# A change to a kernel

A Trainium2 kernel in Tile. Each change is traced through the code before it is run; then its result is given, and at the end why.

## The inputs

From the reference program:

~~~python
D_MODEL = 1024
BATCH = 1
SEQ = 256
DEPTH = 2
HEAD_DIM = 64
NSA_HEADS = 8
NSA_KV_HEADS = 2
NSA_GROUP = NSA_HEADS // NSA_KV_HEADS
MOBA_HEADS = 8
MIX_WIDTH = (NSA_HEADS + MOBA_HEADS) * HEAD_DIM
ROT_DIM = HEAD_DIM // 4
ROPE_THETA = 500000.0
CMP_LEN = 32
CMP_STRIDE = 16
CMP_HIDDEN = 256
SLC_BLOCK = 64
SLC_TOPN = 16
WINDOW = 512
MOBA_BLOCK = 256
MOBA_TOPK = 3
Q_BLOCK = 128
SLC_CHUNK = 128
MOBA_CHUNK = 32
D_FF = 2816
EPS = 1e-6
NEG = -1e30
FORCE_BONUS = 1e4
NSA_Q_COLS = NSA_HEADS * HEAD_DIM
NSA_KV_COLS = 3 * 2 * NSA_KV_HEADS * HEAD_DIM
NSA_GATE_COLS = NSA_HEADS * 3
MOBA_COLS = 3 * MOBA_HEADS * HEAD_DIM
IN_COLS = NSA_Q_COLS + NSA_KV_COLS + NSA_GATE_COLS + MOBA_COLS
RW_HEADS = 8
RW_HEAD_DIM = 64
RW_WIDTH = RW_HEADS * RW_HEAD_DIM
RW_DECAY_RANK = 64
RW_ICLR_RANK = 64
RW_GATE_RANK = 128
RW_COLS = 3 * RW_WIDTH + RW_DECAY_RANK + RW_ICLR_RANK + RW_GATE_RANK
RW_GN_EPS = 64e-5
RET_HEADS = 4
RET_QK_DIM = 64
RET_V_DIM = 128
RET_CHUNK = 128
def setup_inputs(seed=0):
    out = dict(first_inputs(seed))
    for name, value in second_inputs(seed + 1).items():
        if name != "x":
            out[name + "_2"] = value
    return out
def setup_inputs(seed=0):
    import zlib
    import numpy as np
    out = dict(_drawn_inputs(seed))
    spreads = {}
    factors = {'norm_ffn1': 3.579,
     'norm_mix': 4.318,
     'pos_ck': 8.0,
     'norm_ffn2': 4.128,
     'rw_w_up_2': 8.0,
     'rw_a0_2': 6.018,
     'rw_k_k_2': 4.867,
     'rw_k_a_2': 4.236,
     'rw_lnx_g_2': 5.402,
     'rw_lnx_b_2': 8.0,
     'sg_ln_g_2': 6.443,
     'sg_ln_b_2': 23.897,
     'ffn_conv_b_2': 4.942,
     'sg_b_2': 3.03}
    for name, (base, spread) in spreads.items():
        noise = np.random.default_rng([zlib.crc32(name.encode()), seed]).standard_normal(out[name].shape)
        drawn = base * np.exp(spread * noise) if base else spread * noise
        out[name] = __import__('jax').numpy.asarray(drawn.astype(out[name].dtype))
    for name, factor in factors.items():
        out[name] = (out[name] * factor).astype(out[name].dtype)
    return out
~~~

## The kernel

This version passes the check below. Parts that the changes do not touch are left out, as marked.

~~~python
import math
from contextlib import ExitStack
import numpy as np
import concourse.bass as bass
import concourse.tile as tile
from concourse import mybir
F32 = mybir.dt.float32
F32R = mybir.dt.float32r
BF16 = mybir.dt.bfloat16
U32 = mybir.dt.uint32
AF = mybir.ActivationFunctionType
ALU = mybir.AluOpType
AX = mybir.AxisListType
P = 128
D = 1024
S = 256
NT = 2
# ... lines 18 to 26 left out
def constants():
    f = np.float32
    c = {}
    i = np.arange(P)
    c["ident"] = np.eye(P)
    c["cmask"] = np.concatenate([np.zeros((P, P)), np.where(i[None, :] > i[:, None], NEG, 0.0)], 1)
    n = np.arange(16)
    t = np.arange(S).reshape(NT, P)
    ok = (16 * n[None, None] + 31 <= t[:, :, None]) & (n < 15)
    c["cneg"] = np.where(ok, 0.0, NEG).transpose(1, 0, 2).reshape(P, -1)
    c["c01"] = ok.astype(f).transpose(1, 0, 2).reshape(P, -1)
    c["bmask"] = (i[:, None] // 16 == np.arange(8)[None]).astype(f)
    def rope(inv):
        ang = np.arange(S, dtype=f)[:, None] * inv[None].astype(f)
        co, si = np.cos(ang), np.sin(ang)
        full = np.concatenate([co, co, -si, si], 1)
        return full.reshape(NT, P, -1).transpose(1, 0, 2).reshape(P, -1)
    c["rope1"] = rope(np.power(f(500000.0), -(np.arange(0, 16, 2, dtype=f) / f(16))))
    c["rope2"] = rope(f(1.0) / np.power(f(10000.0), np.linspace(0.0, 1.0, 32, dtype=f)))
    lg = np.log(1.0 - 2.0 ** (-5.0 - np.arange(4)))
    diff = i[None, :] - i[:, None]
    dec = np.where(diff[:, None] >= 0, np.exp(np.maximum(diff, 0)[:, None] * lg[None, :, None]), 0.0)
    c["rdec"] = (0.125 * dec).reshape(P, -1)
    c["rkdec"] = 0.125 * np.exp((127.0 - i)[:, None] * lg[None])
    qd = np.exp((i + 1.0)[None] * lg[:, None])
    c["rqdec"] = np.stack([np.repeat(qd[2 * a : 2 * a + 2], 64, axis=0) for a in range(2)], 1).reshape(P, -1)
    c["tri"] = -EM05 * ((i[:, None] <= i[None]).astype(f) - (i[:, None] <= 63))
    c["fcol"] = -EM05 * np.stack([i >= 64, i <= 63], 1)
    incl = (i[:, None] <= i[None]).astype(f)
# ... lines 56 to 61 stand in the diff
        o += v.shape[1]
        cols.append(v.astype(f))
    return np.ascontiguousarray(np.concatenate(cols, 1)), off
CST, COFF = constants()
UNIT = np.zeros((P, 16, 32), np.float32)
for _c in range(16):
    UNIT[:64, _c, _c] = 1.0
    UNIT[64:, _c, _c + 16] = 1.0
def lay_out(inputs):
    a = {k: np.asarray(v) for k, v in inputs.items()}
    out = {}
    out["cst"] = CST
    out["unit"] = UNIT.reshape(P, 512)
    out["x"] = a["x"].reshape(S, D)
    gs = [a[n][l].reshape(KD, P).T for n in NORMS for l in range(DEPTH)]
    out["gains"] = np.concatenate(gs, 1)
    out["pos"] = np.concatenate(
        [a[n][l].reshape(16, P).T for l in range(DEPTH) for n in ("pos_ck", "pos_cv")], 1
    )
    conv = np.concatenate([a["ffn_conv_w_2"], a["ffn_conv_b_2"][:, None]], 1)
# ... lines 82 to 84 left out
    out["rows"] = np.concatenate(
# ... lines 86 to 91 left out
    return {k: np.ascontiguousarray(v) for k, v in out.items()}
class Meter:
    def __init__(self):
        self.t = dict.fromkeys(("PE", "DVE", "ACT", "POOL", "SP"), 0.0)
        self.data, self.used, self.slot, self.cut, self.rings, self.last, self.func = {}, {}, {}, {}, {}, 0.0, None
# ... lines 97 to 101 left out
    def key(self, ap):
        name = ap.tensor.name
        div = self.cut.get(name)
        return name if div is None else (name, ap.offset // div % 2)
    def of(self, aps):
        return max((self.data.get(self.key(a), 0.0) for a in aps), default=0.0)
    def add(self, eng, op, args, kw):
        aps = [a for a in list(args) + list(kw.values()) if hasattr(a, "tensor") and hasattr(a, "free_size")]
        out = [a for a in (args[0] if args else kw.get("out"), kw.get("accum_out")) if a is not None]
        ins = [a for a in aps if all(a is not o for o in out)]
        start = max([self.t[eng]] + [self.data.get(self.key(a), 0.0) + 0.1 for a in ins]
                    + [self.slot.get(a.tensor.name, 0.0) for a in out])
        n = out[0].free_size()
        if op == "dma_start":
            self.t[eng] = start + (1.0 if eng == "POOL" else 0.05)
# ... lines 117 to 124 stand in the diff
                cost = (0.02 if op == "copy" else 0.06) + n * 0.00092
                func = args[2] if len(args) > 2 else None
                if func not in (None, AF.Copy, AF.Identity, AF.Square, self.func):
                    if (self.func, func) not in ((AF.Tanh, AF.Sigmoid), (AF.Sigmoid, AF.Tanh)):
                        cost += 1.3
                    self.func = func
            elif ALU.pow in args:
                cost = 0.3 + 0.16 * n
            else:
                cost = 0.04 + n * (0.0009 if op == "memset" else 0.0023)
            end = start + cost
            self.t[eng] = end
        for a in aps:
            name = a.tensor.name
            self.used[name] = max(self.used.get(name, 0.0), end)
        for a in out:
            k = self.key(a)
            self.data[k] = max(self.data.get(k, 0.0), end)
        if eng != "PE":
            self.last = max(self.last, end)
class Metered:
    def __init__(self, engine, name, meter):
        self.engine, self.name, self.meter = engine, name, meter
    def __getattr__(self, op):
        f = getattr(self.engine, op)
        def call(*args, **kw):
            self.meter.add(self.name, op, args, kw)
            return f(*args, **kw)
# ... lines 153 to 166 left out
NRAW, NSPLIT, AHEAD, PACE = 5, 6, 3, 1.0
class Builder:
    def __init__(self, tc, ctx, A, out):
        self.tc, self.A, self.out = tc, A, out
        self.meter = Meter()
        nc = self.nc = Engines(tc.nc, self.meter)
        self.cp = ctx.enter_context(tc.tile_pool(name="cp", bufs=1))
        self.wp = ctx.enter_context(tc.tile_pool(name="wp", bufs=NRAW))
        self.up = ctx.enter_context(tc.tile_pool(name="up", bufs=5))
# ... lines 176 to 182 left out
    def constants(self):
        nc, A = self.nc, self.A
# ... lines 185 to 187 left out
        self.ident = self.cp.tile([P, P], F32, name="ident")
# ... lines 189 to 192 left out
        for b in range(2):
            c = slice(b * 512, (b + 1) * 512)
            nc.sync.dma_start(self.x[0][:, c], A["x"][0:P, c])
            if b == 0:
                nc.scalar.dma_start(self.ident, A["cst"][:, 0:P])
                nc.scalar.dma_start(self.gains, A["gains"])
        nc.sync.dma_start(self.x[1], A["x"][P:2 * P])
        nc.vector.memset(self.mh, -0.5)
        nc.scalar.copy(self.small("warm", 8, 1), self.mh)
        nc.gpsimd.memset(self.dbd, 0.0)
        def rest():
            yield lambda: self.take_next >= 4
            nc.scalar.dma_start(self.cst, A["cst"][:, P:])
        self.begin(rest(), 0)
    def begin(self, gen, rank=0):
        self.tasks.append(Task(gen, rank))
        self.tasks.sort(key=lambda x: x.rank)
    def step(self, task):
        self.meter.last = self.meter.t["PE"]
# ... lines 212 to 216 left out
        if y is None:
            task.ready = self.meter.last + 0.1
        elif callable(y):
# ... lines 220 to 252 left out
    def c(self, name):
        o, n = COFF[name]
        return self.cst[:, o - P:o - P + n]
    def u(self, name, dt=F32, n=512):
        t = self.up.tile([P, n], dt, tag="u", bufs=NUNIT, name=name)
        return t
    def ps(self, name, tag="px"):
        bufs = 4 if tag == "px" else 2
        t = self.pp.tile([P, 512], F32, tag=tag, bufs=bufs, name=name)
        self.meter.new(t, tag, bufs)
        return t
    def small(self, name, n, bufs=4):
        return self.sp.tile([P, n], F32, tag=f"{name}", bufs=bufs, name=name)
    def bcast(self, ap, n):
        return bass.AP(tensor=ap.tensor, offset=ap.offset, ap=[[0, P], [1, n]])
    def row(self, l, name, n=512, o=0):
# ... lines 269 to 271 left out
    def fetch(self, freed, pace=BIG):
        nc = self.nc
        while True:
            did = False
            if self.dma_next < len(self.plan) and self.dma_next < self.split_next + NRAW:
                ap, k, n = self.plan[self.dma_next]
                raw = self.wp.tile([P, 1024], F32, tag="raw", bufs=NRAW, name="raw")
# ... lines 279 to 285 left out
            if (i < self.dma_next and i < self.take_next + AHEAD and i < freed + NSPLIT
                    and max(m["DVE"], m["ACT"]) < m["PE"] + pace):
                _, k, n = self.plan[i]
                m = k * n
                raw = self.raws.pop(i)
                h = self.wp.tile([P, 1024], F32R, tag="wh", bufs=NSPLIT, name="wh")
                lo = self.wp.tile([P, 1024], F32R, tag="wl", bufs=NSPLIT, name="wl")
# ... lines 293 to 312 left out
        per = max(1, 1024 // n)
# ... lines 314 to 326 left out
    def proj(self, xT, kn, n, evac, tag="ps", head=False):
        ps = [self.ps(f"pj{t}", tag) for t in range(NT)]
        per = max(1, 1024 // n)
        first = min(NSPLIT - 1, kn // per) if head else 1
# ... lines 331 to 333 left out
        while k0 < kn:
# ... lines 335 to 351 left out
            k0, first = k, 1
    def accum(self, hT, kn, after, scale=1.0, tail=NSPLIT - 1):
# ... lines 354 to 358 left out
                acc[t] = [self.ps(f"acc{t}{b}", ("ps", "pq")[t]) for b in range(2)]
# ... lines 360 to 395 left out
    def mean_sq(self, t):
        ss = self.small("ss", 2)
        for b in range(2):
            yield from self.have(t, b)
            self.nc.scalar.activation(self.u("junk", BF16), self.half(t, b), AF.Square, scale=1.0 / 32,
                                      accum_out=ss[:, b:b + 1])
        v, r = self.small("xv", 1), self.small("xr", 1, 6)
        self.nc.gpsimd.tensor_scalar(v, ss[:, 0:1], ss[:, 1:2], EPS, ALU.add, ALU.add)
# ... lines 404 to 412 left out
    def norm(self, t, gi, scaled=False):
        nc = self.nc
        F = "p (k f) -> p k f"
        diag = self.ident
        if scaled:
            r = yield from self.mean_sq(t)
            yield
            diag = self.u("diag", F32, P)
            nc.vector.tensor_scalar(diag, self.ident, r, None, ALU.mult)
            yield
        xg = []
        for i in range(2):
            yield from self.have(t, i)
            pt = self.ps("pt")
            for k in range(4):
                c = slice(k * P, (k + 1) * P)
                if scaled:
                    nc.tensor.matmul(pt[:, c], self.half(t, i)[:, c], diag, start=True, stop=True)
                else:
                    nc.tensor.transpose(pt[:, c], self.half(t, i)[:, c], diag)
            g = self.gains[:, gi * KD + i * 4:gi * KD + i * 4 + 4, None].to_broadcast([P, 4, P])
            xg.append(self.u("xg").rearrange(F, f=P))
            nc.vector.tensor_tensor(xg[i], pt.rearrange(F, f=P), g, ALU.mult)
            nc.scalar.copy(self.xh[:, i * 4:i * 4 + 4, t], xg[i])
        for i in range(2):
            c = slice(i * 4, i * 4 + 4)
            nc.vector.tensor_tensor(self.xl[:, c, t], xg[i], self.xh[:, c, t].bitcast(F32), ALU.subtract)
        self.ready_xT[t] = True
        if not scaled:
            yield
            self.rstd[t] = yield from self.mean_sq(t)
# ... lines 444 to 446 left out
    def turned(self, name, src, m=512):
        pt = self.ps("pt")
        for k in range(m // P):
            self.nc.tensor.transpose(pt[:, k * P:(k + 1) * P], src[:, k * P:(k + 1) * P], self.ident)
        h, lo = self.u(name + "h", F32R), self.u(name + "l", F32R)
        self.nc.scalar.copy(h[:, :m], pt[:, :m])
        yield
        self.nc.vector.tensor_tensor(lo[:, :m], pt[:, :m], h[:, :m].bitcast(F32), ALU.subtract)
        v = "p (k f) -> p k f"
        return h.rearrange(v, f=P), lo.rearrange(v, f=P)
# ... lines 457 to 461 left out
    def ffn(self, after):
        nc = self.nc
        hT = {}
        def turn(h, s, t, n):
            yield [h]
            hT[s // 512, t] = yield from self.turned("hT", h, n)
        for s in range(0, DFF, 512):
# ... lines 469 to 473 left out
            def up(t, p):
                h = self.u("h")
                nc.vector.scalar_tensor_tensor(h[:, :n], p[:, :n], self.rstd[t], sg[t][:, :n], ALU.mult, ALU.mult)
                self.begin(turn(h, s, t, n))
            self.proj(self.xT, KD, n, gate, "ps", s == 0)
            self.proj(self.xT, KD, n, up, "pq")
        def get(k, t):
            self.need(lambda: (k // 4, t) in hT)
            h, lo = hT[k // 4, t]
            return h[:, k % 4], lo[:, k % 4]
        self.accum(get, DFF // P, after, 0.5)
    def residual(self, t, b, acc, scale=1.0):
        xv = self.half(t, b)
        if scale == 1.0:
            self.nc.vector.tensor_tensor(xv, acc, xv, ALU.add)
        else:
            self.nc.vector.scalar_tensor_tensor(xv, acc, scale, xv, ALU.mult, ALU.add)
        self.halves[t] = b + 1
    def rope(self, v, t, name, nh, dim):
        nc = self.nc
        half = dim // 2
        r = self.c(name)[:, t * 2 * dim:(t + 1) * 2 * dim]
        def tab(o, n):
            return r[:, None, o:o + n].to_broadcast([P, nh, n])
        a = self.u("ropa")[:, :nh * dim].rearrange("p (h d) -> p h d", d=dim)
        b = self.u("ropb")[:, :nh * dim].rearrange("p (h d) -> p h d", d=dim)
        nc.vector.tensor_tensor(a, v[:, :, :dim], tab(0, dim), ALU.mult)
        nc.vector.tensor_tensor(b[:, :, :half], v[:, :, half:dim], tab(dim, half), ALU.mult)
        nc.vector.tensor_tensor(b[:, :, half:], v[:, :, :half], tab(dim + half, half), ALU.mult)
        nc.vector.tensor_tensor(v[:, :, :dim], a, b, ALU.add)
    def transpose4(self, name, src):
        pt = self.ps("pt")
        for k in range(4):
            self.nc.tensor.transpose(pt[:, k * P:(k + 1) * P], src[:, k * P:(k + 1) * P], self.ident)
# ... lines 508 to 542 stand in the diff
                    mn = self.small("mn", 2, 6)
                    for e in range(2):
                        c = slice(e * w, (e + 1) * w)
                        nc.vector.tensor_tensor_reduce(sm[:, c], ps[:, c], mask, op0=ALU.add, op1=ALU.min, scale=-0.125,
# ... lines 547 to 562 stand in the diff
            self.proj_plan(self.A["w_in"][l], 0, KD, c0, n)
        self.accum_plan(self.A["w_out"][l], 0, KD)
    def mixer1(self, l, after):
        nc, A = self.nc, self.A
        H64 = "p (h d) -> p h d"
        def group(name, n=512, m=None, then=None):
            r = []
            def evac(t, ps):
                r.append(self.u(name))
                nc.scalar.activation(r[t][:, :m or n], ps[:, :m or n], AF.Copy, scale=self.rstd[t])
                if then is not None:
# ... lines 574 to 597 stand in the diff
                yield [cds[t]]
# ... lines 599 to 675 stand in the diff
            self.rope(km[t].rearrange(H64, d=64), t, "rope1", 8, 16)
        qm = group("qm")
        for t in range(NT):
            self.rope(qm[t].rearrange(H64, d=64), t, "rope1", 8, 16)
        vm = group("vm")
        qmT, kmT = [], []
        def moba():
            yield lambda: (0, 1) in oT
            for t in range(NT):
# ... lines 685 to 719 stand in the diff
            h, lo = oT[k // 4, t]
# ... lines 721 to 728 stand in the diff
            self.wc.append(c)
    def compress(self, l, cT, kc_out, vc_out):
        nc, A = self.nc, self.A
        wk = self.u("wk")[:, :256].rearrange("p (a z d) -> p a z d", a=2, z=2)
        wv = self.u("wv")[:, :128].rearrange("p (a d) -> p a d", a=2)
# ... lines 734 to 761 stand in the diff
        for a in range(2):
            nc.tensor.matmul(pk[:, 0:32], wk[:, a].rearrange("p z d -> p (z d)"), hid[0][:, a], start=a == 0, stop=a == 1)
        for a in range(2):
            nc.tensor.matmul(pk[:, 64:128], hid[1][:, a], wv[:, a], start=a == 0, stop=a == 1)
        kc = self.u("kc")[:, :64].rearrange("p (g z n) -> p g z n", g=2, z=2)
        nc.gpsimd.memset(kc, 0.0)
        for z in range(2):
            nc.vector.tensor_copy(kc[z * 64:(z + 1) * 64, :, z], pk[z * 64:(z + 1) * 64, 0:32].rearrange("p (g n) -> p g n", g=2))
        vc = self.u("vc")
        nc.vector.tensor_tensor(vc.rearrange("p (h d) -> p h d", d=64), pk[:, None, 64:128].to_broadcast([P, 8, 64]),
                                self.c("bmask")[:, :, None].to_broadcast([P, 8, 64]), ALU.mult)
# ... lines 773 to 782 stand in the diff
                nc.tensor.matmul(sc[:, p * 32:(p + 1) * 32], qT[t][:, p], kc[0][:, p // 2].rearrange("p z n -> p (z n)"),
                                 start=True, stop=True)
            s = self.u("cs")[:, :P].rearrange(HN, n=16)
            neg = self.c("cneg")[:, None, t * 16:(t + 1) * 16].to_broadcast([P, 8, 16])
            one = self.c("c01")[:, None, t * 16:(t + 1) * 16].to_broadcast([P, 8, 16])
            nc.vector.scalar_tensor_tensor(s, sc[:, :P].rearrange(HN, n=16), 0.125, neg, ALU.mult, ALU.add)
            m = self.small("cm", 16, 2)
            nc.vector.tensor_reduce(m[:, :8], s, AX.X, ALU.max)
            nc.vector.tensor_tensor(s, s, m[:, :8, None].to_broadcast([P, 8, 16]), ALU.subtract)
            e = self.u("ce")
            ev = e[:, :P].rearrange(HN, n=16)
            nc.scalar.activation(ev, s, AF.Exp)
            nc.vector.tensor_tensor(ev, ev, one, ALU.mult)
            nc.vector.tensor_reduce(m[:, 8:16], ev, AX.X, ALU.add)
# ... lines 797 to 804 stand in the diff
            pt = self.ps("pt")
            nc.tensor.transpose(pt[:, :P], es[t][:, :P], self.ident)
            eT = self.u("eT")
            nc.scalar.copy(eT[:, :P], pt[:, :P])
# ... lines 809 to 818 stand in the diff
        yield
        for b in range(2):
            xv = self.half(t, b)
            self.nc.vector.scalar_tensor_tensor(xv, xv, r, g[b], ALU.mult, ALU.mult)
    def gain_row(self, name):
        g = [self.u("grow") for _ in range(2)]
        for b in range(2):
            self.nc.sync.dma_start(g[b], self.bcast(self.A[name][b * 512:(b + 1) * 512], 512))
        return g
    def conv_plan(self, l):
        w = self.A["ffn_w_up_2"][l]
        for f0 in range(0, DFF // P, 2):
# ... lines 831 to 833 left out
        self.accum_plan(self.A["ffn_w_down_2"][l], 0, DFF // P)
    def conv_ffn(self, l, after):
        nc, A = self.nc, self.A
        cv = self.u("conv")[:, :176].rearrange("p (k j) -> p k j", j=4)
        nc.sync.dma_start(cv, A["conv"][l].rearrange("p (k j) -> p k j", j=4))
        nk = DFF // P
        hT = {}
        for f0 in range(0, nk, 2):
            tags = ("ps", "pq") if f0 % 4 else ("px", "px")
            ps = {(half, f): self.ps("cf", tags[half]) for half in range(2) for f in range(2)}
            for k0 in (0, 4):
                for half in range(2):
# ... lines 846 to 848 left out
                    for f in range(2):
                        c = slice(f * P, (f + 1) * P)
                        for k in range(4):
                            self.mm3(ps[half, f][:, :S], wh[:, k, c], wl[:, k, c],
# ... lines 853 to 857 left out
            for f in range(2):
                self.begin(self.conv_gate(f0 + f, [ps[half, f] for half in range(2)], cv, hT))
        def get(k, t):
            self.need(lambda: k in hT)
            return [hT[k][:, o + t * P:o + (t + 1) * P] for o in (0, S)]
        self.accum(get, nk, after)
    def conv_gate(self, k, ps, cv, hT):
        nc = self.nc
        cs = self.u("cs")
        for half in range(2):
            pr = cv[:, half * (DFF // P) + k]
            o, c = ps[half][:, :S], cs[:, half * S:(half + 1) * S]
            nc.scalar.activation(c, o, AF.Identity, scale=pr[:, 2:3], bias=pr[:, 3:4])
        yield
        for half in range(2):
            pr = cv[:, half * (DFF // P) + k]
            o, c = ps[half][:, :S], cs[:, half * S:(half + 1) * S]
            nc.vector.scalar_tensor_tensor(c[:, 1:], o[:, :-1], pr[:, 1:2], c[:, 1:], ALU.mult, ALU.add)
            nc.vector.scalar_tensor_tensor(c[:, 2:], o[:, :-2], pr[:, 0:1], c[:, 2:], ALU.mult, ALU.add)
        yield
        nc.scalar.activation(cs[:, :S], cs[:, :S], AF.Silu)
        yield
        nc.vector.tensor_tensor(cs[:, :S], cs[:, :S], cs[:, S:], ALU.mult)
        h = self.u("h", F32R)
        nc.scalar.copy(h[:, :S], cs[:, :S])
        yield
        nc.vector.tensor_tensor(h[:, S:], cs[:, :S], h[:, :S].bitcast(F32), ALU.subtract)
        hT[k] = h
    def scaled(self, name, ps, t, n=512, func=AF.Copy):
# ... lines 887 to 889 left out
    def mixer2_plan(self, l):
        w_in, w_b = self.A["w_in_2"][l], self.A["w_branch_2"][l]
        def cols(c0, n=512):
            self.proj_plan(w_in, 0, KD, c0, n)
        def branch(b):
            for hf in range(2):
                self.proj_plan(w_b[b], 0, 4, hf * 512, 512)
# ... lines 897 to 903 left out
        self.accum_plan(self.A["w_out_2"][l], 0, KD)
    def shifted_mix(self, l, st, name, c0, n, eng):
# ... lines 906 to 916 left out
        def mix():
            for t in range(NT):
                yield [prev[t]]
                eng.tensor_tensor(prev[t][:, :n], prev[t][:, :n], p[t][:, :n], ALU.subtract)
                eng.tensor_tensor(prev[t][:, :n], prev[t][:, :n], mu[:, :n], ALU.mult)
                eng.tensor_tensor(p[t][:, :n], p[t][:, :n], prev[t][:, :n], ALU.add)
            yield
            st[name] = p
        self.begin(mix(), 0)
    def mixer2(self, l, after):
        nc, A = self.nc, self.A
# ... lines 928 to 941 left out
        def group(name, func=AF.Copy):
            r = []
            self.proj(self.xT, KD, 512, lambda t, ps: r.append(self.scaled(name, ps, t, 512, func)))
            return r
# ... lines 946 to 952 left out
        def branch(b, hf):
            def get(kk, t):
                self.need(lambda: (b, t) in yT)
                h, lo = yT[b, t]
# ... lines 957 to 965 left out
        GT = {}
# ... lines 967 to 977 left out
        def get(kk, t):
            self.need(lambda: (kk // 4, t) in GT)
            h, lo = GT[kk // 4, t]
            return h[:, kk % 4], lo[:, kk % 4]
        self.accum(get, KD, after, 1.0, 4)
    def retention(self, qk, rv, rg, done):
        nc = self.nc
        F = "p (k f) -> p k f"
# ... lines 986 to 988 left out
        kd = self.u("kd")
# ... lines 990 to 1004 left out
        qs = self.u("qs")[:, :256].rearrange(F, f=P)
        nc.vector.tensor_tensor(qs, qkT[1][:, 0:2], self.c("rqdec").rearrange(F, f=P), ALU.mult)
        yield
        for t in range(NT):
# ... lines 1009 to 1022 left out
            for par in range(2):
                p = self.ps("py")
# ... lines 1025 to 1032 left out
                for j in range(2):
                    h = 2 * j + par
                    nc.scalar.activation(y[:, h * P:(h + 1) * P], p[:, j * P:(j + 1) * P], AF.Square,
                                         accum_out=ss[:, h:h + 1])
# ... lines 1037 to 1045 left out
    def gating(self, l, su, sv, done):
        nc, A = self.nc, self.A
# ... lines 1048 to 1080 left out
    def rw_init(self, l, st):
        nc, A = self.nc, self.A
# ... lines 1083 to 1095 left out
    def rw_ranks(self, l, st):
# ... lines 1097 to 1101 left out
        for t in range(NT):
            pt = self.ps("pt")
# ... lines 1104 to 1144 left out
        st.update(a=a, g=g, fs=fs, pin=pin, pinv=pinv, pex=pex)
# ... lines 1146 to 1152 left out
    def rw_keys(self, l, st):
# ... lines 1154 to 1178 left out
        kr, BT, KT, Kh = [], [], [], []
# ... lines 1180 to 1186 left out
        for t in range(NT):
            BT.append(self.transpose4("BT", bh[t]))
            x = self.up.tile([P, 4, 2, P], F32, tag="kr", name="kr")
            kr.append(x)
            pt = self.ps("pt")
# ... lines 1192 to 1195 left out
        F = "p (k f) -> p k f"
# ... lines 1197 to 1203 left out
        for t in range(NT):
            for par in range(2):
# ... lines 1206 to 1211 left out
                pv = pL.rearrange(F, f=P)
# ... lines 1213 to 1222 left out
        Lc = self.up.tile([P, 32, 32], F32, tag="kr", name="Lc")
        src = sysd.rearrange("b y s t -> (b y) s t")
        for hf in range(2):
            nc.sync.dma_start(Lc[hf * 64:hf * 64 + 64], src)
        nc.gpsimd.memset(Lc.rearrange("p s t -> p (s t)")[:, 0::33], 1.0)
        T = self.u("T").rearrange("p (c t) -> p c t", c=16)
        nc.sync.dma_start(T, self.A["unit"].rearrange("p (c t) -> p c t", c=16))
        st.update(kr=kr, BT=BT, Bh=bh, off=off, Lc=Lc, T=T)
        for t in range(NT):
            sq, kh = self.u("sq"), self.u("kh")
# ... lines 1233 to 1240 left out
        st.update(KT=KT, Kh=Kh)
    def rw_queries(self, l, st):
# ... lines 1243 to 1245 left out
        r, pin, kr = st["r"], st["pin"], st["kr"]
# ... lines 1247 to 1250 left out
        for t in range(NT):
            pt = self.ps("pt")
# ... lines 1253 to 1269 left out
    def rw_products(self, l, st):
# ... lines 1271 to 1273 left out
        kr, BT, KT, v, mrb = (st[n] for n in ("kr", "BT", "KT", "v", "m"))
# ... lines 1275 to 1296 left out
        st.update(mrb=mrb, X=X, Y=Y)
    def rw_chain(self, l, st, done):
# ... lines 1299 to 1303 left out
        kr, off, T, Lc = (st[n] for n in ("kr", "off", "T", "Lc"))
        lnx = self.row(l, "lnx_g"), self.row(l, "lnx_b")
        tmp = self.u("Tt")
# ... lines 1307 to 1330 left out
        for t in range(NT):
# ... lines 1332 to 1349 left out
            if t == 0:
# ... lines 1351 to 1358 left out
                pv = pN.rearrange("p (j f) -> p j f", f=P)
# ... lines 1360 to 1400 left out
def phase_list():
    ph = []
# ... lines 1403 to 1409 left out
def emit(tc, A, out, upto=None):
# ... lines 1411 to 1465 left out
def kernel(**inputs):
# ... lines 1467 to 1470 left out
    A = {
# ... lines 1472 to 1478 left out
~~~

## The check

Each version is built for the chip and then run in the instruction-level simulator with its race detector on. The run must end, and the outputs must be finite and agree with the reference within bounds. A version can fail by a data race, a semaphore race, a deadlock, NaN or inf, wrong values, a read of memory that it has not written, or a refusal by the build. The simulator fills memory that was never written with NaN and refuses most reads of bytes that still belong to an earlier tile. Tile gives a tile its slot at its first write; tiles of one tag take their slots in the order in which the code first writes them, while other ready work may be reordered; a deadlock over slots is found when the kernel is built.

## Change 1, to the kernel above

~~~diff
--- before.py
+++ after.py
@@ -56,6 +56,8 @@
     strict = (i[:, None] < i[None]).astype(f)
     c["mk3"] = np.concatenate([incl, strict, incl], 1)
     c["moff"] = strict * (i[:, None] // 32 < i[None] // 32)
+    j = np.arange(64)
+    c["pair"] = (i[:, None] // 64 == j[None] // 32) & (i[:, None] % 32 == j[None] % 32)
     off, cols, o = {}, [], 0
     for k, v in c.items():
         off[k] = (o, v.shape[1])
@@ -117,8 +119,14 @@
             end = start + n * out[0].partition_size() * 4e-6 / 0.35 + 2.0
         else:
             if eng == "PE":
-                f = 2 if op == "transpose" else 4 if args[2].dtype == F32 else 1
-                cost = f * max(n, args[1].free_size() if f == 4 else 0) / 2400 + 0.003
+                m = args[1].free_size()
+                if op == "transpose":
+                    cost = n / 1200
+                elif args[2].dtype == F32:
+                    cost = max(n, m) / 600 * (1.0 if m > 64 else 0.6 if m > 32 else 0.3)
+                else:
+                    cost = max(n, 2 * m) / 2400
+                cost += 0.003
             elif eng == "DVE":
                 cost = 0.07 + max(a.free_size() for a in aps) / 960
             elif eng == "ACT":
@@ -508,35 +516,45 @@
         o = self.u(name)
         self.nc.scalar.copy(o, pt)
         return o.rearrange("p (k f) -> p k f", f=P)
-    def attend(self, jobs):
+    def attend(self, jobs, place, factor, fresh):
         nc = self.nc
         sms, pes, ptss = {}, {}, {}
-        for i in range(len(jobs) + 3):
-            if i >= 3:
-                t, units = jobs[i - 3]
-                for pts, (_, v, pv, _) in zip(ptss.pop(i - 3), units):
-                    out = pv()
+        for i in range(len(jobs) + 4):
+            if i >= 4:
+                t, j, units = jobs[i - 4]
+                n = t + 1
+                pts = ptss.pop(i - 4)
+                todo = []
+                for u in range(2):
                     for e in range(2):
-                        for kb in range(t + 1):
-                            k = e * (t + 1) + kb
-                            nc.tensor.matmul(out[e], pts[:, k * P:(k + 1) * P], v(e, kb), start=kb == 0, stop=kb == t)
+                        for kb in range(n):
+                            o = place(t, 2 * j + u, e) if fresh else place(t, j, u)
+                            k = e * n + kb
+                            first = fresh and kb == 0
+                            last = kb == n - 1 and (fresh or e == 1)
+                            todo.append(((u, kb, e) if fresh else (e, kb, u), o, units[u][1](e, kb),
+                                         pts[u][:, k * P:(k + 1) * P], first, last))
+                for _, o, v, w, first, last in sorted(todo, key=lambda x: x[0]):
+                    nc.tensor.matmul(o, v, w, start=first, stop=last, skip_group_check=True)
             if 1 <= i <= len(jobs):
-                t, units = jobs[i - 1]
+                t, j, units = jobs[i - 1]
                 w = P * (t + 1)
                 pes[i - 1] = []
-                for (sm, mn), (_, _, _, sums) in zip(sms.pop(i - 1), units):
+                sums = self.small("sums", 4)
+                for u, (sm, mn) in enumerate(sms.pop(i - 1)):
                     pe = self.u("pe")
                     for e in range(2):
                         c = slice(e * w, (e + 1) * w)
                         nc.scalar.activation(pe[:, c], sm[:, c], AF.Exp, scale=-1.0, bias=mn[:, e:e + 1],
-                                             accum_out=sums()[e])
+                                             accum_out=sums[:, 2 * u + e:2 * u + e + 1])
                     pes[i - 1].append(pe)
+                pes[i - 1].append(sums)
             if i < len(jobs):
-                t, units = jobs[i]
+                t, j, units = jobs[i]
                 w = P * (t + 1)
                 mask = self.c("cmask")[:, 256 - w:256]
                 sms[i] = []
-                for score, _, _, _ in units:
+                for score, _ in units:
                     ps = self.ps("sc")
                     score(ps, w)
                     sm = self.u("sm")
@@ -547,16 +565,25 @@
                                                        scalar=BIG, accum_out=mn[:, e:e + 1])
                     sms[i].append((sm, mn))
             if 2 <= i <= len(jobs) + 1:
-                t, units = jobs[i - 2]
-                ptss[i - 2] = []
-                for pe in pes.pop(i - 2):
+                t, j, units = jobs[i - 2]
+                w = P * (t + 1)
+                *pe2, sums = pes[i - 2]
+                r = self.small("rsum", 4)
+                factor(t, j, r, sums)
+                for u, pe in enumerate(pe2):
+                    v = pe[:, :2 * w].rearrange("p (e f) -> p e f", e=2)
+                    nc.vector.tensor_tensor(v, v, r[:, 2 * u:2 * u + 2, None].to_broadcast([P, 2, w]), ALU.mult)
+            if 3 <= i <= len(jobs) + 2:
+                t, j, units = jobs[i - 3]
+                ptss[i - 3] = []
+                for pe in pes.pop(i - 3)[:2]:
                     n = 2 * (t + 1)
                     pt = self.ps("pt")
                     for k in range(n):
                         nc.tensor.transpose(pt[:, k * P:(k + 1) * P], pe[:, k * P:(k + 1) * P], self.ident)
                     pts = self.u("pts")
                     nc.scalar.copy(pts[:, :n * P], pt[:, :n * P])
-                    ptss[i - 2].append(pts)
+                    ptss[i - 3].append(pts)
             yield
     def mixer1_plan(self, l):
         for c0, n in ((512, 512), (1024, 280), (0, 512), (1816, 512), (1304, 512), (2328, 512)):
@@ -574,24 +601,24 @@
                     then(t, ps, r[t])
             self.proj(self.xT, KD, n, evac, "ps", name == "kv1")
             return r
-        cT = [self.up.tile([P, 3, S], F32, tag="kr", name="cT") for i in range(2)]
+        cT = [self.u("cT").rearrange("p (j g n) -> p j g n", j=16, g=2) for i in range(2)]
+        pos = self.small("pos", 32, 2)
+        nc.gpsimd.dma_start(pos, A["pos"][:, l * 32:(l + 1) * 32])
         for i in range(2):
-            nc.gpsimd.memset(cT[i], 0.0)
-            o = (l * 2 + i) * 16
-            pv = cT[i][:, 2, 0:32].rearrange("p (j z) -> p j z", z=2)[:, :, 0]
-            nc.gpsimd.dma_start(pv, A["pos"][:, o:o + 16])
-        cds, kds, gt = [], [], []
-        def twice(t, ps, kv):
-            cd = self.u("cd").rearrange("p (a z d) -> p a z d", z=2, d=64)
-            nc.gpsimd.tensor_copy(cd, kv[:, 0:256].rearrange(H64, d=64)[:, :, None, :].to_broadcast([P, 4, 2, 64]))
-            cds.append(cd)
+            nc.gpsimd.memset(cT[i][:, 8:16, :, 15:16], 0.0)
+        gt = []
         def gates(t, ps, kv):
             g = self.small("gate", 24, 2)
             nc.scalar.activation(g, ps[:, 256:280], AF.Sigmoid, scale=self.rstd[t])
             gt.append(g.rearrange("p (h c) -> p h c", c=3))
-        kv1 = group("kv1", then=twice)
-        kT, qT, qrT, kc, vc = [], [], [], [], []
-        o_nsa = [self.u("onsa") for t in range(NT)]
+        cds, kds = [], []
+        def twice(o, src, n):
+            nc.gpsimd.tensor_copy(o, src.rearrange(H64, d=64)[:, :, None, :].to_broadcast([P, n, 2, 64]))
+        def doubled(t, ps, kv):
+            cds.append(self.u("cd").rearrange("p (a z d) -> p a z d", z=2, d=64))
+            twice(cds[t], kv[:, 0:256], 4)
+        kv1 = group("kv1", then=doubled)
+        kc, vc, qT, kh, kl, qst = [], [], [], [], [], {}
         oT = {}
         def keys():
             for t in range(NT):
@@ -599,77 +626,102 @@
                 pt = self.ps("pt")
                 for k in range(4):
                     nc.tensor.transpose(pt[:, k * P:(k + 1) * P], cds[t][:, k].rearrange("p z d -> p (z d)"), self.ident)
-                pv = pt.rearrange("p (i g f) -> p i g f", i=2, g=2)
+                pv = pt.rearrange("p (i g n j z) -> p i z j g n", i=2, g=2, n=8, z=2)
                 for i in range(2):
-                    nc.scalar.copy(cT[i][0:64, 0:2, t * P:(t + 1) * P], pv[0:64, i])
-                    if t == 0:
-                        nc.scalar.copy(cT[i][64:128, 0:2, 0:P - 1], pv[64:128, i, :, 1:])
-                    else:
-                        nc.scalar.copy(cT[i][64:128, 0:2, P - 1:2 * P - 1], pv[64:128, i])
+                    for z in range(2):
+                        r = slice(z * 64, (z + 1) * 64)
+                        for hf in range(2):
+                            n0 = 1 if hf and t == 0 else 0
+                            o = cT[i][r, hf * 8:hf * 8 + 8, :, 8 * t + n0 - hf:8 * t + 8 - hf]
+                            at = pos[r, i * 16 + hf * 8:i * 16 + hf * 8 + 8, None, None].to_broadcast([64, 8, 2, 8 - n0])
+                            nc.vector.tensor_tensor(o, pv[r, i, z, :, :, n0:], at, ALU.add)
                 yield
             yield from self.compress(l, cT, kc, vc)
         self.begin(keys())
         kv2 = group("kv2", 280, 256, gates)
         for t in range(NT):
-            kd = self.u("kd").rearrange("p (a z d) -> p a z d", z=2, d=64)
-            for i, src in ((0, kv1[t][:, 256:384]), (1, kv2[t][:, 0:128])):
+            kds.append(self.u("kd").rearrange("p (a z d) -> p a z d", z=2, d=64))
+            for e, src in enumerate((kv1[t][:, 256:384], kv2[t][:, 0:128])):
                 self.rope(src.rearrange(H64, d=64), t, "rope1", 2, 16)
-                nc.gpsimd.tensor_copy(kd[:, 2 * i:2 * i + 2],
-                                      src.rearrange(H64, d=64)[:, :, None, :].to_broadcast([P, 2, 2, 64]))
-            kds.append(kd)
+                twice(kds[t][:, 2 * e:2 * e + 2], src, 2)
         qs = group("qn")
         def vs(e, kb, g):
             return kv1[kb][:, 384 + g * 64:448 + g * 64] if e == 0 else kv2[kb][:, 128 + g * 64:192 + g * 64]
+        def stacked(t, hf):
+            qi = self.u("qi", F32R).rearrange("p (h z d) -> p h z d", z=2, d=64)
+            q = qs[t][:, hf * 256:(hf + 1) * 256].rearrange(H64, d=64)
+            nc.scalar.copy(qi[:, :, 0], q)
+            yield
+            nc.vector.tensor_tensor(qi[:, :, 1], q, qi[:, :, 0].bitcast(F32), ALU.subtract)
+            yield
+            pt = self.ps("pt")
+            for h in range(4):
+                nc.tensor.transpose(pt[:, h * P:(h + 1) * P], qi[:, h].rearrange("p z d -> p (z d)").bitcast(F32),
+                                    self.ident)
+            o = self.u("qst", F32R)
+            nc.scalar.copy(o, pt)
+            qst[t, hf] = o.rearrange("p (h f) -> p h f", f=P)
+        def split_oT(b, t, p):
+            h, lo = self.u("oTh", F32R), self.u("oTl", F32R)
+            nc.scalar.copy(h, p)
+            yield
+            nc.vector.tensor_tensor(lo, p, h.bitcast(F32), ALU.subtract)
+            v = "p (k f) -> p k f"
+            oT[b, t] = h.rearrange(v, f=P), lo.rearrange(v, f=P)
         def nsa():
             yield lambda: vc
+            for g in range(2):
+                kh.append(self.u("kh", F32R).rearrange("p (e k f) -> p e k f", e=2, k=2))
+                kl.append(self.u("kl", F32R).rearrange("p (e k f) -> p e k f", e=2, k=2))
             for t in range(NT):
-                kT.append(self.transpose4("kT", kds[t].rearrange("p a z d -> p (a z d)")))
+                pt = self.ps("pt")
+                for k in range(4):
+                    nc.tensor.transpose(pt[:, k * P:(k + 1) * P], kds[t][:, k].rearrange("p z d -> p (z d)"), self.ident)
+                pv = pt.rearrange("p (e g f) -> p g e f", g=2, e=2)
+                for g in range(2):
+                    nc.scalar.copy(kh[g][:, :, t], pv[:, g])
                 qT.append(self.transpose4("qT", qs[t]))
                 self.rope(qs[t].rearrange(H64, d=64), t, "rope1", 8, 16)
+                for g in range(2):
+                    nc.vector.tensor_tensor(kl[g][:, :, t], pv[:, g], kh[g][:, :, t].bitcast(F32), ALU.subtract)
                 yield
             for t in range(NT):
-                qrT.append(self.transpose4("qrT", qs[t]))
-            yield
-            sums = [self.small("sums", 16) for t in range(NT)]
-            pvs = {}
-            def pv_of(t):
-                if t not in pvs:
-                    pvs[t] = [self.ps("pv", "pq") for _ in range(2)]
-                return pvs[t]
+                for hf in range(2):
+                    yield from stacked(t, hf)
+            yield
+            out = {}
+            def out_of(t):
+                if t not in out:
+                    out[t] = self.ps("pv", "pq")
+                return out[t]
             def unit(t, h):
-                g, b = h // 4, 64 * (h % 2)
+                g = h // 4
                 def score(ps, w):
-                    for kb in range(t + 1):
-                        nc.tensor.matmul(ps[:, :2 * w].rearrange("p (e f) -> p e f", e=2)[:, :, kb * P:(kb + 1) * P],
-                                         qrT[t][b:b + 64, h // 2], kT[kb][b:b + 64, g::2], start=True, stop=True)
-                return (score, lambda e, kb: vs(e, kb, g), lambda: [x[:, h * 64:(h + 1) * 64] for x in pv_of(t)],
-                        lambda: [sums[t][:, e * 8 + h:e * 8 + h + 1] for e in range(2)])
-            jobs = [(t, [unit(t, 2 * j), unit(t, 2 * j + 1)]) for t in range(NT) for j in range(4)]
-            cmp = self.compressed(qT, kc, vc, gt, o_nsa)
+                    q = qst[t, g][:, h % 4]
+                    nc.tensor.matmul(ps[:, :2 * w], q, kh[g][:, :, 0:t + 1], start=True, stop=False)
+                    nc.tensor.matmul(ps[:, :2 * w], q, kl[g][:, :, 0:t + 1], start=False, stop=True)
+                return score, lambda e, kb: vs(e, kb, g)
+            def factor(t, j, r, sums):
+                nc.vector.reciprocal(r, sums)
+                r2 = r.rearrange("p (u e) -> p u e", e=2)
+                nc.vector.tensor_tensor(r2, r2, gt[t][:, 2 * j:2 * j + 2, 1:3], ALU.mult)
+            jobs = [(t, j, [unit(t, 2 * j), unit(t, 2 * j + 1)]) for t in range(NT) for j in range(4)]
+            cmp = self.compressed(qT, kc, vc, gt, out_of)
             n = 0
-            for y in self.attend(jobs):
+            def place(t, j, x):
+                return out_of(t)[64 * x:64 * x + 64, j * P:(j + 1) * P]
+            for y in self.attend(jobs, place, factor, False):
                 yield y
                 n += 1
-                if n in (2, 3, 4):
+                if n in (1, 2):
                     for z in cmp:
                         yield z
                         break
-                for t, at in ((0, 7), (1, 11)):
+                if n == 3:
+                    yield from cmp
+                for t, at in ((0, 8), (1, 12)):
                     if n == at:
-                        for z in cmp:
-                            yield z
-                        r = self.small("rsum", 16, 2)
-                        nc.vector.reciprocal(r, sums[t])
-                        for e in range(2):
-                            re = r[:, e * 8:(e + 1) * 8]
-                            nc.vector.tensor_tensor(re, re, gt[t][:, :, e + 1], ALU.mult)
-                            tmp = self.u("tmp")
-                            nc.vector.tensor_tensor(tmp.rearrange(H64, d=64), pvs[t][e].rearrange(H64, d=64),
-                                                    re[:, :, None].to_broadcast([P, 8, 64]), ALU.mult)
-                            nc.gpsimd.tensor_tensor(o_nsa[t], o_nsa[t], tmp, ALU.add)
-            yield
-            for t in range(NT):
-                oT[0, t] = yield from self.turned("oT", o_nsa[t])
+                        self.begin(split_oT(0, t, out[t]), 0)
         self.begin(nsa())
         km = group("km")
         for t in range(NT):
@@ -685,35 +737,29 @@
                 kmT.append(self.transpose4("kmT", km[t]))
                 qmT.append(self.transpose4("qmT", qm[t]))
                 yield
-            sums = [self.small("sums", 16) for t in range(NT)]
-            pvs = {}
-            def pv_of(t):
-                if t not in pvs:
-                    pvs[t] = self.ps("pv", "px")
-                return pvs[t]
-            def unit(t, j, par):
-                hs = [4 * j + par, 4 * j + 2 + par]
-                b = 64 * par
+            out = {}
+            def place(t, j, x):
+                if t not in out:
+                    out[t] = self.ps("pv", "px")
+                return out[t][64 * x:64 * x + 64, j * P:(j + 1) * P]
+            def unit(t, j):
                 def score(ps, w):
-                    for e, h in enumerate(hs):
+                    for e in range(2):
+                        b = 64 * e
                         for kb in range(t + 1):
-                            nc.tensor.matmul(ps[:, e * w + kb * P:e * w + (kb + 1) * P], qmT[t][b:b + 64, h // 2],
-                                             kmT[kb][b:b + 64, h // 2], start=True, stop=True)
-                return (score, lambda e, kb: vm[kb][:, hs[e] * 64:(hs[e] + 1) * 64],
-                        lambda: [pv_of(t)[:, h * 64:(h + 1) * 64] for h in hs], lambda: [sums[t][:, h:h + 1] for h in hs])
+                            nc.tensor.matmul(ps[:, e * w + kb * P:e * w + (kb + 1) * P], qmT[t][b:b + 64, j],
+                                             kmT[kb][b:b + 64, j], start=True, stop=True)
+                return score, lambda e, kb: vm[kb][:, (2 * j + e) * 64:(2 * j + e + 1) * 64]
+            def factor(t, j, r, sums):
+                nc.vector.reciprocal(r, sums)
             n = 0
-            for y in self.attend([(t, [unit(t, j, 0), unit(t, j, 1)]) for t in range(NT) for j in range(2)]):
+            for y in self.attend([(t, j, [unit(t, 2 * j), unit(t, 2 * j + 1)]) for t in range(NT) for j in range(2)],
+                                 place, factor, True):
                 yield y
                 n += 1
-                for t, at in ((0, 5), (1, 7)):
+                for t, at in ((0, 6), (1, 8)):
                     if n == at:
-                        r = self.small("rsum", 16, 2)
-                        nc.vector.reciprocal(r[:, :8], sums[t][:, :8])
-                        om = self.u("om")
-                        nc.vector.tensor_tensor(om.rearrange(H64, d=64), pvs[t].rearrange(H64, d=64),
-                                                r[:, :8, None].to_broadcast([P, 8, 64]), ALU.mult)
-                        yield
-                        oT[1, t] = yield from self.turned("oT", om)
+                        self.begin(split_oT(1, t, out[t]), 0)
         self.begin(moba())
         def get(k, t):
             self.need(lambda: (k // 4, t) in oT)
@@ -721,8 +767,8 @@
             return h[:, k % 4], lo[:, k % 4]
         self.accum(get, KD, after, 1.0, 4)
     def load_wc(self, l):
-        i, q = divmod(len(self.wc), 4)
-        if i < 2:
+        q, i = divmod(len(self.wc), 2)
+        if q < 4:
             c = self.up.tile([P, 4, 256], F32, tag="kr", name="wc")
             w = self.A[("w_ck1", "w_cv1")[i]][l, q * 512:(q + 1) * 512]
             self.nc.sync.dma_start(c, w.rearrange("(k p) f -> p k f", p=P))
@@ -734,28 +780,33 @@
         for z in range(2):
             nc.gpsimd.dma_start(wk[:, :, z], A["w_ck2"][l].rearrange("(a p) d -> p a d", p=P))
         nc.gpsimd.dma_start(wv, A["w_cv2"][l].rearrange("(a p) d -> p a d", p=P))
-        hid, loads = [], self.wc
-        for i in range(2):
-            ph = self.ps("ph")
-            for q in range(4):
-                raw = loads[i * 4 + q]
-                yield [raw]
+        loads = self.wc
+        ph = self.ps("ph")
+        for q in range(4):
+            yield [loads[2 * q], loads[2 * q + 1]]
+            for k in (0, 2):
+                for i in range(2):
+                    for r in range(2):
+                        jj = q * 4 + k + r
+                        c = 32 * (2 * i + r)
+                        nc.tensor.matmul(ph[c:c + 32, :256], cT[i][:, jj].rearrange("p g n -> p (g n)"),
+                                         loads[2 * q + i][:, k + r], start=jj < 2, stop=jj >= 14, skip_group_check=True)
+                if k == 0:
+                    yield
+            for _ in range(2):
                 self.load_wc(l)
-                for k in range(4):
-                    jj = q * 4 + k
-                    rhs = cT[i][:, :, 2 * jj:2 * jj + 225:16]
-                    for hh in range(2):
-                        nc.tensor.matmul(ph[:, hh * 48:hh * 48 + 45], raw[:, k, hh * P:(hh + 1) * P], rhs,
-                                         start=jj == 0 and hh == 0, stop=jj == 15, skip_group_check=True)
-            bias = self.small("cbias", 2)
-            phv = ph[:, :96].rearrange("p (a f) -> p a f", a=2)[:, :, :45].rearrange("p a (g n) -> p a g n", g=3)
-            nc.vector.tensor_copy(bias, phv[:, :, 2, 0])
-            nrep = 1 if i == 0 else 4
-            hk = self.u("hk")[:, :2 * 2 * nrep * 16].rearrange("p (a g r n) -> p a g r n", a=2, g=2, r=nrep)
-            nc.gpsimd.memset(hk, 0.0)
+        hs = self.u("hs")
+        nc.scalar.copy(hs[:, :256], ph[:, :256])
+        yield
+        pt = self.ps("pt")
+        for a in range(2):
+            nc.tensor.matmul(pt[:, a * 64:(a + 1) * 64], hs[:, a * P:(a + 1) * P], self.c("pair"), start=True, stop=True)
+        pv = pt[:, :P].rearrange("p (a i g n) -> p a i g n", a=2, i=2, g=2)
+        hid = []
+        for i, nrep in ((0, 1), (1, 4)):
+            hk = self.u("hk")[:, :64 * nrep].rearrange("p (a g r n) -> p a g r n", a=2, g=2, r=nrep)
             for a in range(2):
-                src = phv[:, a, 0:2, None, :].to_broadcast([P, 2, nrep, 15])
-                nc.scalar.activation(hk[:, a, :, :, 0:15], src, AF.Gelu_apprx_tanh, bias=bias[:, a:a + 1])
+                nc.scalar.activation(hk[:, a], pv[:, a, i, :, None].to_broadcast([P, 2, nrep, 16]), AF.Gelu_apprx_tanh)
             hid.append(hk.rearrange("p a g r n -> p a (g r n)"))
         yield
         pk = self.ps("pk")
@@ -773,10 +824,10 @@
         kc_out.append(kc)
         vc_out.append(vc)
         yield
-    def compressed(self, qT, kc, vc, gt, o_nsa):
+    def compressed(self, qT, kc, vc, gt, out_of):
         nc = self.nc
         HN = "p (h n) -> p h n"
-        es, ms = [], []
+        es = []
         for t in range(NT):
             sc = self.ps("sc")
             for p in range(4):
@@ -797,8 +848,8 @@
             nc.vector.tensor_scalar_max(m[:, 8:16], m[:, 8:16], 1.0)
             nc.vector.reciprocal(m[:, 0:8], m[:, 8:16])
             nc.vector.tensor_tensor(m[:, 0:8], m[:, 0:8], gt[t][:, :, 0], ALU.mult)
+            nc.vector.tensor_tensor(ev, ev, m[:, 0:8, None].to_broadcast([P, 8, 16]), ALU.mult)
             es.append(e)
-            ms.append(m)
         yield
         eTs = []
         for t in range(NT):
@@ -809,10 +860,10 @@
             eTs.append(eT)
         yield
         for t in range(NT):
-            po = self.ps("po")
-            nc.tensor.matmul(po, eTs[t][:, :P], vc[0], start=True, stop=True)
-            nc.vector.tensor_tensor(o_nsa[t].rearrange("p (h d) -> p h d", d=64), po.rearrange("p (h d) -> p h d", d=64),
-                                    ms[t][:, 0:8, None].to_broadcast([P, 8, 64]), ALU.mult)
+            for j in range(4):
+                c = slice(j * P, (j + 1) * P)
+                nc.tensor.matmul(out_of(t)[:, c], vc[0][:, c], eTs[t][:, :P], start=True, stop=False,
+                                 skip_group_check=True)
         yield
     def row_norm(self, t, g):
         r = yield from self.mean_sq(t)
~~~

### Trace

Step 1. Inventory, in diff order.
- `constants`: adds `pair` [128, 64]; `CST` grows by 256 bytes a partition.
- `Meter.add`: PE cost formula only.
- `attend`: one more pipeline stage, with probabilities scaled before their transpose; PV writes [64, 128] blocks through `place`; `start` depends on `fresh`.
- `mixer1`: `cT` moves from tag `kr` to `u`; `pos` is a small tile; keys are laid out per (j, g, n); new `qst`, `kh`, `kl` in F32R; NSA output is one `pq` bank per t, MoBA output one `px` bank per t; `split_oT` reads them.
- `load_wc`: order becomes (q, i).
- `compress`: 32-row outputs in four quadrants of `ph`, then `pair` sums them.
- `compressed`: scales `ev`, then writes `out_of(t)` in four column blocks.

Step 2. `pair`. It is boolean, and `cols.append(v.astype(f))` makes it float. Rows are (i, r, g, n) with 64 rows per i, so `i//64 == j//32` and `i%32 == j%32` sum r=0 and r=1 into column (i, g, n). This is the layout that `pv` in `compress` uses.

Step 3. Is every element of `cT` written? Transposed columns are read as (n 8, j 8, z 2), so token = 16n + 2j + z.
- hf=0 writes n 0..7 for t=0 and 8..15 for t=1.
- hf=1 with t=0 has n0=1 and writes 0:7; with t=1 it writes 7:15. Column 15 comes from `nc.gpsimd.memset(cT[i][:, 8:16, :, 15:16], 0.0)`.

Rows 0:64 are z=0 and rows 64:128 are z=1, both in the doubled transpose. `pos` has 16 columns per i, and its rows are z*64+d. Each add takes one PSUM input and one SBUF input. Full coverage.

Step 4. `compress` matmuls. Does `start=jj < 2` break a group? jj=0 goes to quadrants 0 and 2 and jj=1 to quadrants 1 and 3 (c = 32*(2i+r)). Each quadrant gets one start, and every later jj lands in the same quadrant because r = jj mod 2. The Trainium skill's PSUM page makes the zero region bank × written quadrants, so these four groups are independent. Output starts are 0, 32, 64, 96, which the TensorE page lists as column tile positions. `hs` then reads 128×256 written values.

Column n=15 of `hid` is no longer zeroed. It holds finite values; `c01` has `n < 15`, so `nc.vector.tensor_tensor(ev, ev, one, ALU.mult)` zeroes its weight. No harm.

Step 5. `load_wc`. `divmod(len, 2)` gives q then i, so `loads[2*q + i]` is chunk q of weight i. Two loads are added for every two consumed, stopping at eight. The initial preload is in left-out lines.

Step 6. `attend` indices. NSA has 8 jobs, so i runs 0..11. PV for jobs 0..3 (t=0) is at i=4..7, and `split_oT(0, 0)` begins at n=8, after i=7. Jobs 4..7 finish at i=11, and n=12 follows. MoBA: jobs 0, 1 at i=4, 5 with n=6; jobs 2, 3 at i=6, 7 with n=8. Stage 2 reads `pes[i-2]` before the stage with i-3 pops an older key. `sums` has four columns, all written by `accum_out` before `reciprocal`.

Step 7. Score operands. `q` is stacked (hi, lo) over 128 rows, `kh` and `kl` are doubled keys, all F32R. For t=1 the moving operand has 2·2·128 = 512 columns, one bank. First `start=True, stop=False`, then the residual accumulates on the same region. Correct.

Step 8. MoBA PV, `fresh=True`. The sort key is (u, kb, e). For t=1, u=0: kb=0 e=0 starts in quadrants 0-1, e=1 starts in quadrants 2-3, then kb=1 for both accumulates. Only then does u=1 start and clear the bank's bits. Does clearing hurt u=0? Its group is complete and data are not cleared. Closed.

Step 9. NSA PV, `fresh=False`. `first = fresh and kb == 0` is False for every one of these matmuls, so each must add onto what `compressed` left in the bank. The seed is written so:
`nc.tensor.matmul(out_of(t)[:, c], vc[0][:, c], eTs[t][:, :P], start=True, stop=False, skip_group_check=True)` inside `for j in range(4)`.

`out_of(t)` is one [128, 512] F32 tile, 2048 bytes: exactly one bank. Each matmul has 128 output rows, hence all four quadrants. By hand for t=0:
- j=0: clears the bank's bits, writes columns 0..127, sets their bits.
- j=1: `start=True` again clears the whole bank on all quadrants, then sets bits for columns 128..255. Columns 0..127 keep data but have clear bits.
- j=2 and j=3 do likewise. At the end only columns 384..511 have set bits.

The PSUM page states precisely this: a second `first_mm` clears the first group's bits, and the first group's next matmul without `first_mm` overwrites its partial sum, with no error.

Step 10. Does anything between restore the bits? The seeds run by n=3 through `yield from cmp`. At i=4, job (0, j=0) first issues (e=0, kb=0, u=0) to rows 0..63, columns 0..127 without start. Bits are clear, so it overwrites the compressed result; u=1 does so in rows 64..127. The e=1 matmuls then add. Jobs j=1 and j=2 behave the same; j=3 alone accumulates correctly. The same holds for t=1. PE order makes this the same on any schedule, and `skip_group_check=True` is passed on these calls.

Could the region be narrower than the bank? The replaced `compress` used `start=jj == 0 and hh == 0` for two column groups of one bank, consistent with whole-bank clearing.

Step 11. Effect: heads 0..5 lose the gated compressed branch for all tokens; heads 6, 7 keep it. Values remain finite. `split_oT` passes them to `w_out` in both layers.

Step 12. Remaining places. Two `pq` banks hold t=0 and t=1, released by `split_oT`; MoBA's outputs hold at most two of four `px` banks. Tag `u` gains some live tiles (`qst` 4, `kh` 2, `kl` 2 against `kT`, `qrT`, `o_nsa`), but `NUNIT` is not printed, so no total can be formed.

Step 13. Weighing. The certain fault is the repeated `start=True` on one bank, silently dropping three quarters of the seeded compressed output. A slot deadlock over `u` is only possible and rests on unseen numbers. The forecast is finite but wrong values.

Verdict before the run: it gives wrong values (chance of passing: 8 in 100).

### Result

The version failed with a data race.

~~~text
PsumBankConflict: PSUM bank conflict (core 0): PE WRITE(sc_2850) and the earlier PE WRITE(sc_2850) both use PSUM bank 4, partitions 0-31, and nothing orders them: the earlier instruction is PE instruction #1466 and engine PE is only synchronized with PE instructions through #1445. PSUM collision: two Tensor Engine matmuls from different row tiles (stationary operands at SBUF partitions 0 and 64, tiling mode 64x128) write the same PSUM bank quadrant (partitions 0-127 and 0-127) without ordering. The PE array runs different row tiles of one tiling mode concurrently; on trn2 this is NRT error 1004 (PSUM_COLLISION) at 4 or more fp32 columns per matmul and silently wrong sums at 1-2 columns.
Prior Instruction I-2851 :  PE Matmult wait:S[Activation_49]>=223 out=[dt.float32@sc_2850_set:[[512, 128], [1, 128]]] in=[dt.float32@kmT_2809_set:[[512, 64], [1, 128]], dt.float32@qmT_2816_set:[[512, 64], [1, 128]]] start_tensor_calc=True stop_tensor_calc=True tile_size=(64, 128) tile_position=(0, 0) 
Current Instruction I-2852 :  PE Matmult out=[dt.float32@sc_2850_set+128:[[512, 128], [1, 128]]] in=[dt.float32@kmT_2809_set+32768:[[512, 64], [1, 128]], dt.float32@qmT_2816_set+32768:[[512, 64], [1, 128]]] start_tensor_calc=True stop_tensor_calc=True tile_size=(64, 128) tile_position=(64, 0)  update:S[PE_49]+=8
~~~

## Trying a fix

The message names I-2851 and I-2852: `kmT` and `qmT` start at SBUF partition 0, then 64, and both matmuls write `sc_2850`, bank 4, at columns 0 and 128, unordered. In MoBA's `score` the change set `b = 64 * e` inside `for e in range(2)`, so one bank receives both row tiles; formerly `par` fixed `b` per bank. A repair can give each score bank heads of one parity. Using `par` again adds no bank; PV must then place head `4 * j + 2 * e + par` in rows `64 * u`, column block `2 * j + e`, with `e` outermost, so no group's start interrupts another in its quadrants. No other printed score matmul mixes row tiles. Step 9's separate fault, four seed starts clearing one bank's bits, is also mended: only block 0 starts.

~~~diff
--- before.py
+++ after.py
@@ -529,9 +529,9 @@
                     for e in range(2):
                         for kb in range(n):
-                            o = place(t, 2 * j + u, e) if fresh else place(t, j, u)
+                            o = place(t, 2 * j + e, u) if fresh else place(t, j, u)
                             k = e * n + kb
                             first = fresh and kb == 0
                             last = kb == n - 1 and (fresh or e == 1)
-                            todo.append(((u, kb, e) if fresh else (e, kb, u), o, units[u][1](e, kb),
+                            todo.append(((e, kb, u), o, units[u][1](e, kb),
                                          pts[u][:, k * P:(k + 1) * P], first, last))
                 for _, o, v, w, first, last in sorted(todo, key=lambda x: x[0]):
@@ -743,16 +743,17 @@
                     out[t] = self.ps("pv", "px")
                 return out[t][64 * x:64 * x + 64, j * P:(j + 1) * P]
-            def unit(t, j):
+            def unit(t, j, par):
+                hs = [4 * j + par, 4 * j + 2 + par]
+                b = 64 * par
                 def score(ps, w):
-                    for e in range(2):
-                        b = 64 * e
+                    for e, h in enumerate(hs):
                         for kb in range(t + 1):
-                            nc.tensor.matmul(ps[:, e * w + kb * P:e * w + (kb + 1) * P], qmT[t][b:b + 64, j],
-                                             kmT[kb][b:b + 64, j], start=True, stop=True)
-                return score, lambda e, kb: vm[kb][:, (2 * j + e) * 64:(2 * j + e + 1) * 64]
+                            nc.tensor.matmul(ps[:, e * w + kb * P:e * w + (kb + 1) * P], qmT[t][b:b + 64, h // 2],
+                                             kmT[kb][b:b + 64, h // 2], start=True, stop=True)
+                return score, lambda e, kb: vm[kb][:, hs[e] * 64:(hs[e] + 1) * 64]
             def factor(t, j, r, sums):
                 nc.vector.reciprocal(r, sums)
             n = 0
-            for y in self.attend([(t, j, [unit(t, 2 * j), unit(t, 2 * j + 1)]) for t in range(NT) for j in range(2)],
+            for y in self.attend([(t, j, [unit(t, j, 0), unit(t, j, 1)]) for t in range(NT) for j in range(2)],
                                  place, factor, True):
                 yield y
@@ -863,5 +864,5 @@
             for j in range(4):
                 c = slice(j * P, (j + 1) * P)
-                nc.tensor.matmul(out_of(t)[:, c], vc[0][:, c], eTs[t][:, :P], start=True, stop=False,
+                nc.tensor.matmul(out_of(t)[:, c], vc[0][:, c], eTs[t][:, :P], start=j == 0, stop=False,
                                  skip_group_check=True)
         yield
~~~

Each MoBA score bank now sees one row tile, and PV still fills the layout that `split_oT` reads. Seed block 0 clears the whole bank; blocks 1 to 3 overwrite on clear bits and set them, so later PV adds everywhere. No tile is added and the order of first writes stays. The remaining risk is a fault later in the run that the race hid; the printed indices, recounted, show none. Chance of passing: 87 in 100.

The patched version passed the check.

The run confirms that the reported conflict is gone and that outputs agree with the reference; the patched version was not run on a chip. The patch cures the fault: each MoBA score bank receives one row tile, with no order added. It gives up only the change's grouping of adjacent heads in a MoBA unit; a separate `ps` per row tile would also keep the row tiles apart, but it needs more score tiles and was not run. The seed edit was not run alone, so the need for it is not proven.

## Why change 1 failed

The rule that decides the race is in the Trainium skill's PSUM page: different row tiles may not write one bank at the same time, an error measured where they share a 32-partition quadrant of it, and disjoint columns do not help. Each of these score matmuls writes all four quadrants. Queue order is not enough, since the array runs row tiles concurrently. Before the change, one `b = 64 * par` served both heads of a unit, and each unit had its own score tile. A chip would be harmed: the page reports error 1004 at four or more columns, and each of these matmuls writes 128.

The seeds fall under another rule of that page. A matmul with start clears the written-bits of its whole bank in the quadrants it writes, and a later matmul without start overwrites where the bit is clear.

The trace in hindsight. No step visited the MoBA `score`. Step 7, titled score operands, covers only the stacked NSA scores, whose contraction uses all 128 rows. Step 8 turns straight to "MoBA PV". That the MoBA scores kept their safe form was never checked, though the diff shows `b` moving from the unit into the loop over one `ps`.

The fault of steps 9 and 10 is sound by the PSUM page. The race stopped the first run, so its wrong values were never observed; the patched version mends both faults together. Step 13 was wrong only in taking wrong values as the way this version would fail: outputs are compared only after a run that ends.

To carry over. When a change regroups matmuls whose operands cover fewer than 128 rows, list for each PSUM bank and quadrant the start partitions of the operands that write it. Two different row tiles of one tiling mode in one quadrant of one bank need an ordering beyond the PE queue, or separate banks, even for disjoint columns.
